# A change to a kernel

A Trainium2 kernel in raw Bass. Each change is traced through the code before it is run; then its result is given, and at the end why.

## The inputs

From the reference program:

~~~python
D_MODEL = 1024
BATCH = 1
SEQ = 256
DEPTH = 2
DEC_BATCH = 1
DEC_SEQ = 256
PAST_LEN = 128
SSD_EXPAND = 2
D_INNER = SSD_EXPAND * D_MODEL
SSD_HEAD_DIM = 64
SSD_HEADS = D_INNER // SSD_HEAD_DIM
SSD_GROUPS = 8
SSD_STATE = 128
SSD_CHUNK = 128
D_CONV = 5
GN = SSD_GROUPS * SSD_STATE
CONV_DIM = D_INNER + 2 * GN
ATTN_HEAD_DIM = 64
HEADS_PER_GROUP = 8
DILATION_GROUPS = ((128, 1), (512, 4), (2048, 16))
ATTN_HEADS = HEADS_PER_GROUP * len(DILATION_GROUPS)
ATTN_WIDTH = ATTN_HEADS * ATTN_HEAD_DIM
ATTN_OUT_WIDTH = HEADS_PER_GROUP * ATTN_HEAD_DIM
REL_BUCKETS = 32
REL_MAX_DISTANCE = 1024
PEER_HEADS = 8
PEER_N_KEYS = 128
PEER_EXPERTS = PEER_N_KEYS * PEER_N_KEYS
PEER_KEY_DIM = 256
PEER_HALF = PEER_KEY_DIM // 2
PEER_TOPK = 16
PEER_TOKEN_BLOCK = 128
RMS_EPS = 1e-6
OFF_XBC = D_INNER
OFF_DT = OFF_XBC + CONV_DIM
OFF_Q = OFF_DT + 2 * SSD_HEADS
OFF_K = OFF_Q + ATTN_WIDTH
OFF_V = OFF_K + ATTN_WIDTH
OFF_GATE = OFF_V + ATTN_WIDTH
_drawn_inputs = setup_inputs
def setup_inputs(seed: int = 0) -> dict:
    key = jax.random.key(seed)
    ks = jax.random.split(key, 24)
    f32 = jnp.float32
    nrm = lambda k, shape, scale: jax.random.normal(k, shape, f32) * scale
    dt0 = jnp.exp(jax.random.uniform(ks[7], (DEPTH, 2, SSD_HEADS), f32, np.log(1e-3), np.log(1e-1)))
    return {
        'x_prompt': nrm(ks[0], (BATCH, SEQ, D_MODEL), 1.0),
        'x_sample': nrm(ks[1], (DEC_BATCH, DEC_SEQ, D_MODEL), 1.0),
        'rel_bias': nrm(ks[2], (REL_BUCKETS, ATTN_HEADS), 0.5),
        'norm1_w': 1.0 + nrm(ks[3], (DEPTH, D_MODEL), 0.05),
        'w_in': nrm(ks[4], (DEPTH, D_MODEL, IN_COLS), D_MODEL ** -0.5),
        'conv_w': nrm(ks[5], (DEPTH, D_CONV, CONV_DIM), D_CONV ** -0.5),
        'conv_b': nrm(ks[6], (DEPTH, CONV_DIM), 0.01),
        'A_log': jnp.log(jax.random.uniform(ks[8], (DEPTH, 2, SSD_HEADS), f32, 1.0, 16.0)),
        'dt_bias': dt0 + jnp.log(-jnp.expm1(-dt0)),
        'D_skip': 1.0 + nrm(ks[9], (DEPTH, SSD_HEADS), 0.1),
        'ssd_norm_w': 1.0 + nrm(ks[10], (DEPTH, D_INNER), 0.05),
        'w_ssd_out': nrm(ks[11], (DEPTH, D_INNER, D_MODEL), D_INNER ** -0.5),
        'w_attn_out': nrm(ks[12], (DEPTH, ATTN_OUT_WIDTH, D_MODEL), ATTN_OUT_WIDTH ** -0.5),
        'w_out': nrm(ks[13], (DEPTH, D_MODEL, D_MODEL), D_MODEL ** -0.5),
        'norm2_w': 1.0 + nrm(ks[14], (DEPTH, D_MODEL), 0.05),
        'w_query': nrm(ks[15], (DEPTH, D_MODEL, PEER_HEADS * PEER_KEY_DIM), D_MODEL ** -0.5),
        'sub_keys': nrm(ks[16], (DEPTH, 2, PEER_N_KEYS, PEER_HALF), PEER_HALF ** -0.5),
        'expert_u': nrm(ks[17], (DEPTH, PEER_EXPERTS, D_MODEL), D_MODEL ** -0.5),
        'expert_v': nrm(ks[18], (DEPTH, PEER_EXPERTS, D_MODEL), PEER_HEADS ** -0.5),
        'final_norm_w': 1.0 + nrm(ks[19], (D_MODEL,), 0.05),
    }
def setup_inputs(seed=0):
    import zlib
    import numpy as np
    out = dict(_drawn_inputs(seed))
    spreads = {}
    factors = {}
    for name, (base, spread) in spreads.items():
        noise = np.random.default_rng([zlib.crc32(name.encode()), seed]).standard_normal(out[name].shape)
        drawn = base * np.exp(spread * noise) if base else spread * noise
        out[name] = __import__('jax').numpy.asarray(drawn.astype(out[name].dtype))
    for name, factor in factors.items():
        out[name] = (out[name] * factor).astype(out[name].dtype)
    return out
~~~

## The kernel

This version passes the check below. Parts that the changes do not touch are left out, as marked.

~~~python
from contextlib import ExitStack
import numpy as np
import concourse.bass as bass
from concourse import mybir
F32 = mybir.dt.float32
BF16 = mybir.dt.bfloat16
U32 = mybir.dt.uint32
U16 = mybir.dt.uint16
ALU = mybir.AluOpType
ACT = mybir.ActivationFunctionType
AX = mybir.AxisListType.X
P = 128
D = 1024
KD = D // P
SEQ = 256
# ... lines 16 to 20 left out
GROUPS = 8
RH = 4
HD = 64
SSD_HEADS = 32
# ... lines 25 to 27 left out
NG = 3
# ... lines 29 to 47 left out
NEG = -1e30
# ... lines 49 to 62 left out
DIAGS = 5
# ... lines 64 to 97 left out
def place(name, i=0, f=0.0):
    return AT[name] + EACH[name] * (i + f)
# ... lines 100 to 111 left out
PW_DTB = PW_CONV + GROUPS * 32
# ... lines 113 to 116 left out
C_ID, C_LE, C_GE, C_ONE, C_MF, C_MB, C_I16 = 0, 128, 256, 384, 512, 640, 768
CW = C_I16 + 16
RW = 2 * SEQ
BW = SEQ + P
# ... lines 121 to 127 left out
def constants():
# ... lines 129 to 134 left out
    c[:, C_MF:C_MF + P] = np.where(i[None, :] >= i[:, None], 0.0, NEG)
    c[:, C_MB:C_MB + P] = np.where(i[None, :] <= i[:, None], 0.0, NEG)
    c[:, C_I16:C_I16 + 16] = np.arange(16)
    return c
def bias_constants():
    d = np.arange(RW) - (SEQ - 1)
    hot = (t5_bucket(d)[None, :] == np.arange(REL_BUCKETS)[:, None]).astype(np.float32)
    mask = np.full((NG * 8, RW), NEG, np.float32)
    for g, (win, dil) in enumerate(WINDOWS):
        ok = (d % dil == 0) & (np.abs(d // dil) <= (win // 2) // dil)
        mask[g * 8:(g + 1) * 8, ok] = 0.0
    out = np.zeros((56, RW), np.float32)
    out[0:32] = hot
    out[32:56] = mask
# ... lines 149 to 151 left out
        self.sem, self.per_pass = sem, per_pass
    def at(self, m, n):
        return m * self.per_pass + n
def spread(ap, axis, n):
    s = ap.unsqueeze(axis)
    shape = list(s.shape)
    shape[axis] = n
    return s.broadcast_to(shape)
# ... lines 160 to 167 left out
def build(nc, x_prompt, x_sample, consts, biases, rel, par, w_ssd, w_att, w_mrg, w_out, w_qry, w_uv,
          w_n2, w_final, y_prompt, y_sample):
    with ExitStack() as ctx:
        def sb(name, shape, dt=F32):
            return ctx.enter_context(nc.sbuf_tensor(name, shape, dt))
        def sem(name):
# ... lines 174 to 180 stand in the diff
        sums = ctx.enter_context(nc.psum_tensor("sums", [P, 2, 512], F32))
        def pb(i, n=512):
            return banks[:, i, 0:n]
        def pb2(i):
# ... lines 185 to 191 left out
        cst = sb("cst", [P, CW])
# ... lines 193 to 206 left out
        ident = cst[:, C_ID:C_ID + P]
        le = cst[:, C_LE:C_LE + P]
        ge = cst[:, C_GE:C_GE + P]
        ones = cst[:, C_ONE:C_ONE + P]
        WORDS = 10768
        arena = sb("arena", [P, WORDS])
        used = [0]
        def cut(*shape, dt=F32):
            n = 1
            for s in shape:
                n *= s
            words = n if dt in (F32, U32) else (n + 1) // 2
            o = used[0]
            used[0] += words
            assert used[0] <= WORDS, used[0]
            v = arena[:, o:o + words]
            if dt is not F32:
                v = v.bitcast(dt)
            if len(shape) > 1:
                names = " ".join(f"d{i}" for i in range(len(shape)))
                v = v.rearrange(f"p ({names}) -> p {names}", **{f"d{i}": s for i, s in enumerate(shape)})
            return v
        xn = [cut(D) for _ in range(2)]
        used[0] = 0
        sc = cut(2, 2 * PH * P)
        junk = cut(D)
        n2b = cut(D)
        after_n = used[0]
# ... lines 235 to 241 stand in the diff
        E = cut(RH, 6 * P)
        Eb = E.rearrange("p r (k c) -> p r k c", c=P)
        cxb1 = [cut(SEQ) for _ in range(2)]
        late_room = used[0]
        zs1 = cut(2, SEQ)
        y3 = cut(2, SEQ)
        sq = cut(2, SEQ)
        sqsum = cut(2, SEQ)
        while_heads = used[0]
        CBs = cut(2 * SEQ)
        cxa = [cut(SEQ) for _ in range(2)]
        cxb = [[cut(SEQ) for _ in range(2)], cxb1]
        zs = [cut(2, SEQ), zs1]
        spare = used[0]
# ... lines 256 to 262 stand in the diff
        qk = [cut(SEQ) for _ in range(6)]
        vtok = cut(2, 3 * P)
        Pm = cut(4, 3 * SEQ)
        PTt = [cut(6 * SEQ) for _ in range(2)]
        mx, nm, den, rden = (cut(4) for _ in range(4))
        assert used[0] >= while_heads
        BM = cut(6, BW)
        used[0] = 0
        mT = cut(8, SEQ)
        sg = [[cut(SEQ) for _ in range(2)] for _ in range(2)]
        t1, t2 = cut(SEQ), cut(SEQ)
        def routing_room(whole):
            at = [0]
            def part(*shape, dt=F32):
# ... lines 277 to 282 left out
                v = v if dt is F32 else v.bitcast(dt)
# ... lines 284 to 286 left out
                return v.rearrange(f"p ({names}) -> p {names}", **{f"d{i}": s for i, s in enumerate(shape)})
# ... lines 288 to 294 left out
        used[0] = while_heads
        v16x16 = [cut(4 * SLOTS_T), late_keys[:, :]]
        work = [cut(4 * SLOTS_T), late_keys[:, :]]
# ... lines 298 to 303 left out
        used[0] = spare
        ij = cut(2, SLOTS_T, dt=BF16)
        Ge = cut(PH, TOPK)
        gsum = cut(PH)
        grec = cut(PH)
        qT = [yT[:, n, :] for n in range(2 * PH)]
        used[0] = 0
        fin = [cut(D) for _ in range(2)]
        used[0] = 4 * D
        fjunk = cut(D)
        wfin = cut(D)
        w_in = [sem(f"w_in{j}") for j in range(RING)]
        unit = count("unit", NU)
# ... lines 317 to 319 left out
        n_ss, n_ms, n_sqrt, n_rs, n_xn, n_xn1, n_tr, hT_ok = (count(n, k) for n, k in (
            ("n_ss", 4), ("n_ms", 2), ("n_sqrt", 2), ("n_rs", 2), ("n_xn", 2), ("n_xn1", 2), ("n_tr", 8), ("hT_ok", 8)))
        dt_mm, dt_ax, dt_u, dt_w, dt_ln, dt_a, dt_c, dt_l, dt_cs, dt_T = (count(n, k) for n, k in (
# ... lines 323 to 330 stand in the diff
            ("sq_ok", 1), ("y_ok", 2), ("sq_sum", 1)))
        r_mm, r_ms, r_sq, r_ok = (count(n, 1) for n in ("r_mm", "r_ms", "r_sq", "r_ok"))
        bm_in = count("bm_in", 16 * 4)
        p_ev, vt_mm, vt_ok, s_mm, s_v, s_nm, p_x, p_r, p_f, t_mm, t_ev, o_mm, o_ok = (count(n, 4 * k) for n, k in (
            ("p_ev", 6), ("vt_mm", 1), ("vt_ok", 2), ("s_mm", 4), ("s_v", 4), ("s_nm", 4), ("p_x", 4), ("p_r", 1),
            ("p_f", 4), ("t_mm", 6), ("t_ev", 6), ("o_mm", 1), ("o_ok", 1)))
        sg_ok, m_v, mT_ok = count("sg_ok", 16), count("m_v", 24), count("mT_ok", 8)
        out_mm, x_mid, n2_in = count("out_mm", 1), count("x_mid", 2), count("n2_in", 16)
        q_ev, q_s, q_sv = count("q_ev", 16), count("q_s", PH), count("q_sv", PH)
        k_v, i_ok, s_d, s_e, s_v2 = (sem(n) for n in ("k_v", "i_ok", "s_d", "s_e", "s_v2"))
        xn_ok = count("xn_ok", 2)
        g_in = [sem(f"g_in{n}") for n in range(NB)]
        u_done, g_ge, g_w, d_ok, v_pe, v_dve = (sem(n) for n in ("u_done", "g_ge", "g_w", "d_ok", "v_pe", "v_dve"))
        x_add = count("x_add", 2)
# ... lines 345 to 361 left out
        def _(sp):
            sp.dma_start(cst[:, :], consts).then_inc(cst_in, 16)
# ... lines 364 to 366 left out
            def load(m, u):
# ... lines 368 to 374 left out
                src = {"ssd": lambda: w_ssd[l, i, j], "att": lambda: w_att[l, i, j], "mrg": lambda: w_mrg[l, i, j],
                       "out": lambda: w_out[l, j], "qry": lambda: w_qry[l, j]}[name]()
                cols = 512 if name == "mrg" and j == 4 else UNIT
                sp.dma_start(ring_of(u)[:, 0:cols], src[:, 0:cols]).then_inc(w_in[s], 16)
            for m in range(PASSES):
                for n, u in enumerate(UNITS):
# ... lines 381 to 384 left out
            for s, dst in enumerate((y_prompt, y_sample)):
# ... lines 386 to 392 left out
        def _(pool):
# ... lines 394 to 396 left out
            for hp in range(4):
                for j in range(2):
                    src = bass.AP(tensor=r_dram.tensor, offset=(2 * hp + j) * RW + P - 1, ap=[[8 * RW, NG], [-1, P], [1, BW]])
# ... lines 400 to 420 stand in the diff
                pool.wait_ge(m_ok.sem, m_ok.at(m, 2 * GROUPS))
                pool.wait_ge(bias_out, 16 * 8)
                bias_tiles(0)
# ... lines 424 to 441 left out
            def tick(p, k):
                n = p * SLOTS_P + k
                if n == 0:
                    for first in range(AHEAD):
                        gather(first)
# ... lines 447 to 455 left out
        def _(pe):
# ... lines 457 to 459 left out
            def project(m, name, i, j, out, rhs, start=True, stop=True, k0=0, n=KD):
                w = ring_of((name, i, j))
                loaded(pe, m, (name, i, j))
                for k in range(n):
                    mm = pe.matmul(out, w[:, k * P:(k + 1) * P], rhs[:, k0 + k, :], start=start and k == 0,
                                   stop=stop and k == n - 1)
                mm.then_inc(unit.sem, 1)
            def mixer(m):
                def norm(w):
                    for t in range(2):
# ... lines 470 to 473 left out
                        for half in range(2):
                            for k in range(4):
                                kk = 4 * half + k
                                mm = pe.transpose(pb(2 * t + half)[:, k * P:(k + 1) * P], xn[t][:, kk * P:(kk + 1) * P], ident)
                            mm.then_inc(n_tr.sem, 1)
# ... lines 479 to 486 left out
                for t in range(2):
                    for k in range(KD):
                        mm = pe.matmul(pb(4)[:, t * 64:(t + 1) * 64], hT[:, k, t * P:(t + 1) * P],
                                       pr[:, PW_WDT + 64 * k:PW_WDT + 64 * (k + 1)], start=(k == 0), stop=(k == KD - 1))
                mm.then_inc(dt_mm.sem, 1)
                def decay_sums():
                    pe.wait_ge(dt_a.sem, dt_a.at(m, 1))
                    for d, tri in ((0, le), (1, ge)):
                        first, second = (0, 1) if d == 0 else (1, 0)
                        cols = slice(32 * d, 32 * d + 32)
                        for t, parts in ((first, [(tri, first)]), (second, [(ones, first), (tri, second)])):
                            for n, (tile, src) in enumerate(parts):
                                pe.matmul(pb(4)[:, t * 64 + 32 * d:t * 64 + 32 * d + 32], tile, da[:, src, cols],
                                          start=(n == 0), stop=(n == len(parts) - 1))
                    for d, tri in ((0, le), (1, ge)):
                        first, second = (0, 1) if d == 0 else (1, 0)
                        cols = slice(32 * d, 32 * d + 32)
                        for t, parts in ((first, [(tri, first)]), (second, [(ones, first), (tri, second)])):
                            for n, (tile, src) in enumerate(parts):
# ... lines 506 to 511 stand in the diff
                        pe.wait_ge(y_v.sem, y_v.at(m, 2 * g))
                    else:
                        pe.wait_ge(dt_T.sem, dt_T.at(m, 2))
                    for q in range(2):
                        for si in range(2):
                            for r in (2 * q, 2 * q + 1):
                                mm = pe.matmul(pb(4)[64 * (r % 2):64 * (r % 2) + 64, q * SEQ:(q + 1) * SEQ],
                                               xtok[:, si, r * HD:(r + 1) * HD],
                                               E[:, r, P + si * SEQ:P + (si + 1) * SEQ], start=(si == 0), stop=(si == 1))
                    mm.then_inc(y_mm.sem, 1)
                for g in range(GROUPS):
                    for j in range(6):
                        if g:
                            if j == 0:
                                pe.wait_ge(cb_ev.sem, cb_ev.at(m, g))
                            elif j == 1:
                                pe.wait_ge(xt_ok.sem, xt_ok.at(m, g))
                            elif j < 4:
                                pe.wait_ge(c_ok.sem, c_ok.at(m, 4 * g - 4 + j + 1))
                            elif j == 4:
                                pe.wait_ge(z_s.sem, z_s.at(m, g))
# ... lines 533 to 538 stand in the diff
                    yield place("ssd", g, 0.93)
                    pe.wait_ge(c_s.sem, c_s.at(m, 4 * g + 2))
                    for si in range(2):
                        mm = pe.matmul(pb(0)[:, si * SEQ:(si + 1) * SEQ], cxa[0][:, si * P:(si + 1) * P], cxa[1],
                                       start=True, stop=True)
                    mm.then_inc(cb_mm.sem, 1)
                    pe.wait_ge(c_s.sem, c_s.at(m, 4 * g + 4))
                    for t in range(2):
                        for i in range(2):
                            mm = pe.transpose(pb(1)[:, t * SEQ + i * P:t * SEQ + (i + 1) * P],
                                              cxb[g % 2][i][:, t * P:(t + 1) * P], ident)
                    mm.then_inc(xt_mm.sem, 1)
                    yield place("ssd", g, 1.0)
                for hp in range(4):
                    for u in range(6):
                        if hp == 0:
                            if u == 0:
                                pe.wait_ge(cb_ev.sem, cb_ev.at(m, GROUPS))
                            elif u == 1:
                                pe.wait_ge(xt_ok.sem, xt_ok.at(m, GROUPS))
                            elif u == 4:
                                pe.wait_ge(y_v.sem, y_v.at(m, 2 * GROUPS))
                            elif u == 5:
                                pe.wait_ge(z_s.sem, z_s.at(m, GROUPS))
                        elif u < 4:
                            pe.wait_ge(t_ev.sem, t_ev.at(m, 6 * hp - 6 + (5, 6, 3, 4)[u]))
                        elif u == 4:
                            pe.wait_ge(o_ok.sem, o_ok.at(m, hp))
# ... lines 567 to 573 stand in the diff
                    def scores(qt):
                        if qt == 0:
                            pe.wait_ge(p_ev.sem, p_ev.at(m, 6 * hp + 6))
                        else:
                            pe.wait_ge(s_v.sem, s_v.at(m, 4 * hp + 2))
                        for g in range(NG):
                            for j in range(2):
                                hd = slice(64 * j, 64 * j + 64)
                                mm = pe.matmul(pb2(2 + 2 * j)[:, g * SEQ:(g + 1) * SEQ], qk[2 * g][hd, qt * P:(qt + 1) * P],
                                               qk[2 * g + 1][hd, :], start=True, stop=True)
                                if g == NG - 1:
                                    mm.then_inc(s_mm.sem, 1)
                    def values_of(t):
                        first = ("att", hp, 6)
# ... lines 588 to 590 left out
                        w = ring_all[:, SLOT[first] * UNIT:(SLOT[first] + 3) * UNIT]
                        for k in range(KD):
                            mm = pe.matmul(pb(t, 3 * P), hT[:, k, t * P:(t + 1) * P], w[:, k * 3 * P:(k + 1) * 3 * P],
                                           start=(k == 0), stop=(k == KD - 1))
                        if t == 0:
                            mm.then_inc(vt_mm.sem, 1)
                        else:
                            mm.then_inc(unit.sem, 3)
# ... lines 599 to 606 left out
                    if hp == 0:
                        pe.wait_ge(s_v.sem, s_v.at(m, 4))
                        pe.wait_ge(sq_sum.sem, sq_sum.at(m, GROUPS))
                        for i in range(2):
                            mm = pe.matmul(pb(5, SEQ), ones, sqsum[:, i, :], start=(i == 0), stop=(i == 1))
                        mm.then_inc(r_mm.sem, 1)
                    for n in range(6):
# ... lines 614 to 617 left out
                        elif n >= 4:
                            pe.wait_ge(t_ev.sem, t_ev.at(m, 6 * hp + n - 3))
                        for q in range(4):
                            gk, qt = 2 * mm3 + q // 2, q % 2
                            mm = pe.transpose(pb((0, 1, 2, 3, 0, 1)[n])[:, q * P:(q + 1) * P],
                                              Pm[:, 2 * qt + j, gk * P:(gk + 1) * P], ident)
                        mm.then_inc(t_mm.sem, 1)
                    yield place("att", hp, 0.88)
                    pe.wait_ge(t_ev.sem, t_ev.at(m, 6 * hp + 6))
                    for gk in range(6):
                        g, kt = gk // 2, gk % 2
                        for j in range(2):
                            mm = pe.matmul(pb(4)[64 * j:64 * j + 64, 0:SEQ], vtok[:, kt, g * P + 64 * j:g * P + 64 * j + 64],
                                           PTt[j][:, gk * SEQ:(gk + 1) * SEQ], start=(gk == 0), stop=(gk == 5))
                    mm.then_inc(o_mm.sem, 1)
# ... lines 633 to 635 left out
                pe.wait_ge(y_ok.sem, y_ok.at(m, 2 * GROUPS))
                for c in range(8):
                    def free(o):
# ... lines 639 to 644 left out
                        elif o % 6 == 4:
# ... lines 646 to 660 left out
                for k in range(KD):
# ... lines 662 to 664 left out
                    for t in range(2):
                        for nh in range(2):
                            mm = pe.matmul(pb(2 + 2 * t + nh), mT[:, k, t * P:(t + 1) * P], ring_of(u)[:, nh * 512:(nh + 1) * 512],
                                           start=k == 0, stop=k == KD - 1)
                            if k == KD - 1 and t == 0 and nh:
                                mm.then_inc(out_mm.sem, 1)
                    mm.then_inc(unit.sem, 1)
# ... lines 672 to 675 left out
                def key_scores(h):
# ... lines 677 to 679 left out
                    for t in range(2):
                        for s in range(2):
                            mm = pe.matmul(pb(4 + h % 2)[:, t * 2 * P + s * P:t * 2 * P + (s + 1) * P],
                                           qT[2 * h + s][:, t * P:(t + 1) * P], pr[:, PW_KEYS + s * P:PW_KEYS + (s + 1) * P],
                                           start=True, stop=True)
                    mm.then_inc(q_s.sem, 1)
# ... lines 686 to 693 left out
            def tick(p, k):
                for q in sums_after(k):
# ... lines 696 to 704 left out
                    for h in range(2):
                        mm = pe.matmul(sum_banks(p, t)[:, h, :], diag[e % DIAGS][:, :],
                                       rows[n % NB][:, D + 512 * h:D + 512 * h + 512], start=q == mine[0], stop=q == mine[-1])
                    mm.then_inc(v_pe, 1)
# ... lines 709 to 713 left out
        def _(act):
# ... lines 715 to 720 left out
            def softmax(n):
                m, t, lo, hi = PARTS[n]
                act.wait_ge(s_d, n + 1)
                act.activation(Ge[:, lo:hi], Ge[:, lo:hi], ACT.Exp).then_inc(s_e, 1)
            def mixer(m):
# ... lines 726 to 746 left out
                act.activation(aexp, pr[:, PW_ALOG:PW_ALOG + 64], ACT.Exp).then_inc(dt_u.sem, 1)
                yield place("norm", 0, 0.92)
                act.wait_ge(dt_ax.sem, dt_ax.at(m, 1))
                act.activation(du, dax, ACT.Exp, scale=-1.0).then_inc(dt_u.sem, 1)
                act.wait_ge(dt_w.sem, dt_w.at(m, 1))
# ... lines 752 to 766 stand in the diff
                        act.wait_ge(sq_sum.sem, sq_sum.at(m, g))
                    act.activation(sq, y3, ACT.Square).then_inc(sq_ok.sem, 1)
                    if m and g == 4:
                        act.wait_ge(s_v2, 3 * part_of(m - 1, SLOTS_T) + 3)
                    for i in range(2):
# ... lines 772 to 790 stand in the diff
                    yield place("ssd", g, 0.81)
                    for j in range(4):
                        act.wait_ge(c_ok.sem, c_ok.at(m, 4 * g + j + 1))
                        act.activation(conv_out(g, j), conv_out(g, j), ACT.Silu).then_inc(c_s.sem, 1)
                    if g >= 2:
                        act.wait_ge(y3_ok.sem, y3_ok.at(m, g - 1))
                    act.wait_ge(unit.sem, used_up(m, "ssd", g, 5))
                    act.activation(zs[g % 2], pb(5).rearrange("p (i t) -> p i t", i=2), ACT.Silu).then_inc(z_s.sem, 1)
                    yield place("ssd", g, 0.97)
                    act.wait_ge(cb_mm.sem, cb_mm.at(m, g + 1))
                    if g:
                        act.wait_ge(m_ok.sem, m_ok.at(m, 2 * g))
                    act.activation(CBs, pb(0), ACT.Copy).then_inc(cb_ev.sem, 1)
                    act.wait_ge(xt_mm.sem, xt_mm.at(m, g + 1))
                    act.activation(xtok, pb(1).rearrange("p (t c) -> p t c", t=2), ACT.Copy).then_inc(xt_ok.sem, 1)
# ... lines 806 to 819 stand in the diff
                            after_heads(GROUPS - 1)
                    if hp == 1:
                        act.wait_ge(r_ms.sem, r_ms.at(m, 1))
# ... lines 823 to 827 left out
                    for c in range(4):
                        act.wait_ge(s_nm.sem, s_nm.at(m, 4 * hp + c + 1))
                        act.activation(Pm[:, c, :], Pm[:, c, :], ACT.Exp, bias=nm[:, c:c + 1],
                                       accum_out=den[:, c:c + 1]).then_inc(p_x.sem, 1)
                    yield place("att", hp, 0.8)
                    act.wait_ge(unit.sem, used_up(m, "att", hp, 8))
# ... lines 834 to 870 left out
            def tick(p, k):
# ... lines 872 to 883 left out
                for q in (k - 1, k):
                    if sum_on_pe(p, q):
# ... lines 886 to 889 left out
                        act.activation(diag[e % DIAGS][:, :], ident, ACT.Copy, scale=wgt[:, q:q + 1]).then_inc(d_ok, 1)
# ... lines 891 to 907 left out
        def _(v):
            v.wait_ge(cst_in, 16)
            v.tensor_copy(iota16[:, :], cst[:, C_I16:C_I16 + 16]).then_inc(iota_ok, 1)
            v.wait_ge(rel_in, 48)
            v.wait_ge(rel_mm, 1)
            v.tensor_tensor(row_rel[0:NG * 8], pb(0)[0:NG * 8, :], mask_rel[0:NG * 8], ALU.add).then_inc(row_ok, 1)
            v.wait_ge(iota_ok, 1)
            v.wait_ge(x_in, 16)
            def best16(at, src, val, pos):
                def step(n, ins):
                    ins.then_inc(k_v, 1)
# ... lines 919 to 940 left out
            def route(n, piece):
# ... lines 942 to 946 left out
                def link(ins):
                    steps[0] += 1
                    ins.then_inc(k_v, 1)
# ... lines 950 to 980 left out
                elif piece == 1:
                    link(v.tensor_copy(iint[:, :, ks], ij[:, :, ks]))
                    for n in range(4):
                        ins = v.tensor_scalar(bits[:, n, :, ks], iint[:, :, ks], 1 << n, None, ALU.bitwise_and)
# ... lines 985 to 995 left out
                else:
                    link(v.tensor_scalar(row[t][:, ks], idh[t][:, 0, ks], float(P), float(l * EXPERTS), ALU.mult, ALU.add))
                    v.tensor_tensor(idx[:, 2 * b + t, ks], row[t][:, ks], idh[t][:, 1, ks], ALU.add).then_inc(i_ok, 1)
                    if n:
                        v.wait_ge(s_v2, 3 * n)
                    v.tensor_tensor(Ge[:, hs], cvh[:, hs], spread(cvh[:, hs, 0], 2, TOPK), ALU.subtract).then_inc(s_d, 1)
            def gates(n):
# ... lines 1003 to 1005 left out
                v.tensor_reduce(gsum[:, hs], Ge[:, hs], AX, ALU.add).then_inc(s_v2, 1)
# ... lines 1007 to 1009 left out
                v.tensor_tensor(gate[:, 2 * (m % 2) + t, ks].rearrange("p (h k) -> p h k", h=hi - lo), Ge[:, hs],
                                spread(grec[:, hs], 2, TOPK), ALU.mult).then_inc(s_v2, 1)
            def mixer(m):
                l, b = m // 2, m % 2
                def norm(w, name):
                    yield place(name, 0, 0.2)
                    v.wait_ge(n_ss.sem, n_ss.at(m, 2 * w + 2))
                    v.tensor_scalar(stat[:, 4:6], stat[:, 0:2], 1.0 / D, EPS, ALU.mult, ALU.add).then_inc(n_ms.sem, 1)
# ... lines 1018 to 1023 left out
                    for n in range(4):
# ... lines 1025 to 1027 left out
                        v.tensor_tensor(hT[:, 4 * half:4 * half + 4, t * P:(t + 1) * P],
                                        pb(n).rearrange("p (k t) -> p k t", k=4),
                                        spread(pr[:, o:o + 4], 2, P), ALU.mult).then_inc(hT_ok.sem, 1)
# ... lines 1031 to 1036 left out
                def link(ins):
                    step[0] += 1
                    ins.then_inc(dt_v.sem, 1)
                    v.wait_ge(dt_v.sem, dt_v.at(m, step[0]))
                link(v.tensor_tensor(dr0, pb(4, P).rearrange("p (t h) -> p t h", t=2),
                                     spread(pr[:, PW_DTB:PW_DTB + 64], 1, 2), ALU.add))
                v.scalar_tensor_tensor(out=dax, in0=dr0, scalar=-1.0, in1=dr0, op0=ALU.mult, op1=ALU.max).then_inc(dt_ax.sem, 1)
                v.wait_ge(dt_u.sem, dt_u.at(m, 2))
                v.tensor_scalar(dw, du, 1.0, None, ALU.add).then_inc(dt_w.sem, 1)
                v.wait_ge(dt_w.sem, dt_w.at(m, 1))
                link(v.tensor_scalar(dd, dw, -1.0, None, ALU.add))
                link(v.tensor_scalar(dz, dd, 0.0, None, ALU.is_equal))
                link(v.tensor_tensor(dd, dd, dz, ALU.add))
# ... lines 1050 to 1052 left out
                link(v.tensor_tensor(dd, dd, dz, ALU.add))
                link(v.tensor_tensor(dd, dd, du, ALU.mult))
                v.scalar_tensor_tensor(out=dtv, in0=dr0, scalar=0.0, in1=dd, op0=ALU.max, op1=ALU.add).then_inc(dt_v.sem, 1)
                v.wait_ge(dt_v.sem, dt_v.at(m, 9))
                v.scalar_tensor_tensor(out=da, in0=dtv, scalar=-1.0, in1=spread(aexp, 1, 2),
                                       op0=ALU.mult, op1=ALU.mult).then_inc(dt_a.sem, 1)
                v.tensor_scalar(dtc, dtv, 1e-37, None, ALU.max).then_inc(dt_c.sem, 1)
                def conv(g, j):
                    v.wait_ge(c_acc.sem, c_acc.at(m, 4 * g + j + 1))
                    for q, k in enumerate((0, 1, 3, 4)):
# ... lines 1063 to 1065 left out
                        col = PW_CONV + g * 32 + 8 * j + k
                        ins = v.scalar_tensor_tensor(out=acc, in0=pb(j)[:, lo + o:lo + o + w], scalar=pr[:, col:col + 1], in1=acc,
                                                     op0=ALU.mult, op1=ALU.add)
                        if q < 3:
                            ins.then_inc(c_tap.sem, 1)
# ... lines 1071 to 1083 stand in the diff
                    v.tensor_tensor(own, own, Eb[:, :, 0:6:5, :], ALU.add).then_inc(added.sem, 1)
                    v.wait_ge(added.sem, added.at(m, g + 1))
                    v.wait_ge(cb_ev.sem, cb_ev.at(m, g + 1))
                    for q in range(2):
                        both = E[:, 2 * q:2 * q + 2, P:5 * P]
                        v.tensor_tensor(both, both, spread(CBs, 1, 2), ALU.mult).then_inc(m_ok.sem, 1)
                def after_heads(g):
                    v.wait_ge(y_mm.sem, y_mm.at(m, g + 1))
                    if g:
                        v.wait_ge(y_ok.sem, y_ok.at(m, 2 * g))
                    for i in range(2):
                        q = PW_CONV + g * 32 + 8 * (2 + i) + 6
                        v.scalar_tensor_tensor(out=y3[:, i, :], in0=cxb[g % 2][i], scalar=pr[:, q:q + 1],
                                               in1=pb(4)[:, i * SEQ:(i + 1) * SEQ], op0=ALU.mult, op1=ALU.add).then_inc(y_v.sem, 1)
                    v.wait_ge(y_v.sem, y_v.at(m, 2 * g + 2))
                    v.wait_ge(z_s.sem, z_s.at(m, g + 1))
                    v.tensor_tensor(y3, y3, zs[g % 2], ALU.mult).then_inc(y3_ok.sem, 1)
                def squares(g):
                    v.wait_ge(sq_ok.sem, sq_ok.at(m, g + 1))
                    if g:
                        v.wait_ge(sq_sum.sem, sq_sum.at(m, g))
                        v.tensor_tensor(sqsum, sqsum, sq, ALU.add).then_inc(sq_sum.sem, 1)
                    else:
                        v.tensor_copy(sqsum, sq).then_inc(sq_sum.sem, 1)
                for g in range(GROUPS):
                    if g:
                        yield place("ssd", g, 0.07)
# ... lines 1111 to 1120 stand in the diff
                        if g == 0 and j == 2:
                            yield place("ssd", g, 0.47)
                            v.wait_ge(dt_cs.sem, dt_cs.at(m, 1))
                            v.wait_ge(dt_l.sem, dt_l.at(m, 1))
                            v.scalar_tensor_tensor(out=bneg, in0=pb(4, P).rearrange("p (t h) -> p t h", t=2), scalar=-1.0,
                                                   in1=lndt, op0=ALU.mult, op1=ALU.add).then_inc(dt_T.sem, 1)
                            v.tensor_copy(aT[0:64], pb(4)[0:64, 256:512]).then_inc(dt_T.sem, 1)
# ... lines 1128 to 1140 stand in the diff
                yield place("att", 0, 0.43)
                squares(GROUPS - 1)
                for hp in range(4):
                    yield place("att", hp, 0.53)
# ... lines 1145 to 1147 left out
                    else:
                        v.wait_ge(sq_sum.sem, sq_sum.at(m, GROUPS))
                    for c in range(4):
# ... lines 1151 to 1153 left out
                        v.tensor_tensor_reduce(Pm[:, c, :].rearrange("p (g k) -> p g k", g=NG),
                                               pb2(2 + 2 * j)[:, 0:3 * SEQ].rearrange("p (g k) -> p g k", g=NG), near,
                                               1.0, -3e38, ALU.add, ALU.max, mx[:, c:c + 1]).then_inc(s_v.sem, 1)
# ... lines 1157 to 1166 left out
                    if hp == 0:
                        yield place("att", hp, 0.95)
                        v.wait_ge(r_mm.sem, r_mm.at(m, 1))
                        v.tensor_scalar(rstdB[:, :], pb(5, SEQ), 1.0 / D_INNER, EPS, ALU.mult, ALU.add).then_inc(r_ms.sem, 1)
                    if hp == 1:
                        v.wait_ge(r_sq.sem, r_sq.at(m, 1))
                        v.reciprocal(rstdB[:, :], rstdB[:, :]).then_inc(r_ok.sem, 1)
                        v.wait_ge(y_ok.sem, y_ok.at(m, 2 * GROUPS))
                for c in range(8):
# ... lines 1176 to 1191 left out
                    v.tensor_tensor(mT[:, c, :], t1, t2, ALU.add).then_inc(mT_ok.sem, 1)
                yield place("out", 0, 0.98)
                for t in range(2):
# ... lines 1195 to 1199 left out
                    v.tensor_tensor(xo, xo, pb2(2 + 2 * t), ALU.add).then_inc(x_mid.sem, 1)
# ... lines 1201 to 1225 left out
            def add_sums(p, t):
# ... lines 1227 to 1231 left out
                v.tensor_tensor(xo, xo, sum_banks(p, t).rearrange("p b d -> p (b d)"), ALU.add).then_inc(x_add.sem, 1)
            def tick(p, k):
# ... lines 1234 to 1239 left out
                v.tensor_tensor_reduce(u, u, xn2[:, (n // SLOTS_T) % 3, :], 1.0, 0.0, ALU.mult, ALU.add, hid[:, k:k + 1]).then_inc(u_done, 1)
                for q in sums_after(k):
# ... lines 1242 to 1248 left out
                    v.scalar_tensor_tensor(out=xo, in0=rows[before % NB][:, D:], scalar=wgt[:, q:q + 1], in1=xo,
                                           op0=ALU.mult, op1=ALU.add).then_inc(v_dve, 1)
# ... lines 1251 to 1254 left out
            def final(s, t):
                n = 2 * s + t
                v.wait_ge(f_ss, n + 1)
                v.tensor_scalar(stat[:, 20 + n:21 + n], stat[:, 16 + n:17 + n], 1.0 / D, EPS, ALU.mult, ALU.add).then_inc(f_v, 1)
# ... lines 1259 to 1289 left out
        att = np.zeros((4, 9, P, UNIT), np.float32)
        for hp in range(4):
# ... lines 1292 to 1343 left out
~~~

## The check

Each version is built for the chip and then run in the instruction-level simulator with its race detector on. The run must end, and the outputs must be finite and agree with the reference within bounds. A version can fail by a data race, a semaphore race, a deadlock, NaN or inf, wrong values, a read of memory that it has not written, or a refusal by the build. The simulator fills memory that was never written with NaN and refuses most reads of bytes that still belong to an earlier tile.

## Change 1, to the kernel above

~~~diff
--- before.py
+++ after.py
@@ -174,7 +174,6 @@
             return ctx.enter_context(nc.semaphore(name))
         def count(name, per_pass):
             return Count(sem(name), per_pass)
-        a_dram = nc.dram_tensor("a_rows", [2, SSD_HEADS, SEQ], F32).ap()
         r_dram = nc.dram_tensor("bias_rows", [NG * 8, RW], F32).ap()
         bias_dram = nc.dram_tensor("bias_tiles", [4, P, 6, BW], F32).ap()
         banks = ctx.enter_context(nc.psum_tensor("banks", [P, 6, 512], F32))
@@ -235,7 +234,8 @@
         first = rows[NB - 1]
         rel_w, hot_rel, mask_rel, row_rel = first[:, 3 * RW:3 * RW + NG * 8], first[:, 0:RW], first[:, RW:2 * RW], first[:, 2 * RW:3 * RW]
         used[0] = 0
-        aBC = cut(2, RH, SEQ)
+        aT = cut(SEQ)
+        used[0] = 2 * RH * SEQ
         bneg = cut(2, 64)
         xtok = cut(2, 2 * P)
         decays = used[0]
@@ -256,7 +256,6 @@
         used[0] = decays
         dr0, dax, du, dw, dln, dd, dz, da, dtv, dtc, lndt = (cut(2, 64) for _ in range(11))
         aexp = cut(64)
-        aT = cut(SEQ)
         def conv_out(g, j):
             return cxa[j] if j < 2 else cxb[g % 2][j - 2]
         used[0] = 0
@@ -323,8 +322,8 @@
             ("dt_mm", 1), ("dt_ax", 1), ("dt_u", 2), ("dt_w", 1), ("dt_ln", 1), ("dt_a", 1), ("dt_c", 1), ("dt_l", 1),
             ("dt_cs", 1), ("dt_T", 2)))
         dt_v = count("dt_v", 9)
-        aT_out, bc_in = count("aT_out", 16), count("bc_in", 16 * GROUPS)
-        masked, ex, added, m_ok = (count(n, k * GROUPS) for n, k in (("masked", 2), ("ex", 4), ("added", 1), ("m_ok", 2)))
+        bc_mm, bc_far = count("bc_mm", 4 * GROUPS), count("bc_far", 4 * GROUPS)
+        masked, ex, added, m_ok = (count(n, k * GROUPS) for n, k in (("masked", 4), ("ex", 4), ("added", 1), ("m_ok", 2)))
         c_acc, c_tap, c_ok, c_s = (count(n, k * GROUPS) for n, k in (("c_acc", 4), ("c_tap", 12), ("c_ok", 4), ("c_s", 4)))
         z_s, cb_mm, cb_ev, xt_mm, xt_ok, y_mm, y_v, y3_ok, sq_ok, y_ok, sq_sum = (count(n, k * GROUPS) for n, k in (
             ("z_s", 1), ("cb_mm", 1), ("cb_ev", 1), ("xt_mm", 1), ("xt_ok", 1), ("y_mm", 1), ("y_v", 2), ("y3_ok", 1),
@@ -400,21 +399,6 @@
                     dst = bias_dram[hp, :, 3 * j:3 * j + 3, :].rearrange("q g k -> g q k")
                     pool.dma_start(dst, src).then_inc(bias_out, 16)
             def mixer(m):
-                def decay_rows(g):
-                    src = spread(a_dram[:, g * RH:(g + 1) * RH, :].rearrange("d h t -> d (h t)"), 0, P)
-                    pool.dma_start(aBC.rearrange("p d h t -> p d (h t)"), src).then_inc(bc_in.sem, 16)
-                yield place("ssd", 0, 0.5)
-                pool.wait_ge(dt_T.sem, dt_T.at(m, 2))
-                if m:
-                    pool.wait_ge(bc_in.sem, bc_in.at(m, 0))
-                pool.dma_start(a_dram.rearrange("d h t -> (d h) t"), aT[0:64]).then_inc(aT_out.sem, 16)
-                yield place("ssd", 0, 0.65)
-                pool.wait_ge(aT_out.sem, aT_out.at(m, 16))
-                decay_rows(0)
-                for g in range(1, GROUPS):
-                    yield place("ssd", g, 0.4)
-                    pool.wait_ge(ex.sem, ex.at(m, 4 * g))
-                    decay_rows(g)
                 def bias_tiles(hp):
                     pool.dma_start(BM, bias_dram[hp]).then_inc(bm_in.sem, 16)
                 yield place("att", 0, 0.22)
@@ -506,6 +490,18 @@
                                 mm = pe.matmul(pb(4)[32 * d:32 * d + 32, 256 + t * P:256 + (t + 1) * P], da[:, src, cols], tile,
                                                start=(n == 0), stop=(n == len(parts) - 1))
                     mm.then_inc(dt_cs.sem, 1)
+                def decay_rows(g, c):
+                    if c:
+                        pe.wait_ge(bc_far.sem, bc_far.at(m, 4 * g + c))
+                    elif g:
+                        pe.wait_ge(y_v.sem, y_v.at(m, 2 * g))
+                    else:
+                        pe.wait_ge(dt_T.sem, dt_T.at(m, 2))
+                    for i in range(2):
+                        at = 32 * (c // 2) + RH * g + 2 * (c % 2) + i
+                        mm = pe.matmul(pb(4)[:, i * SEQ:(i + 1) * SEQ], ident[0:64, at:at + 1].broadcast_to([64, P]), aT[0:64],
+                                       start=True, stop=True)
+                    mm.then_inc(bc_mm.sem, 1)
                 def heads(g):
                     pe.wait_ge(m_ok.sem, m_ok.at(m, 2 * g + 2))
                     if g:
@@ -533,6 +529,8 @@
                         project(m, "ssd", g, j, pb(j, SEQ) if j < 4 else pb(5)[:, (j - 4) * SEQ:(j - 3) * SEQ], hT)
                         if g == 0 and j == 2:
                             decay_sums()
+                        if g and j < 4:
+                            decay_rows(g - 1, j)
                         yield place("ssd", g, 0.133 * (j + 1))
                     if g:
                         heads(g - 1)
@@ -567,7 +565,11 @@
                         else:
                             pe.wait_ge(s_v.sem, s_v.at(m, 4 * hp))
                             pe.wait_ge(r_ms.sem, r_ms.at(m, 1))
+                        if hp == 0 and u == 0:
+                            decay_rows(GROUPS - 1, 0)
                         project(m, "att", hp, u, pb(u, SEQ), hT)
+                        if hp == 0 and u < 3:
+                            decay_rows(GROUPS - 1, u + 1)
                         yield place("att", hp, 0.077 * (u + 1))
                         if hp == 0 and u == 3:
                             heads(GROUPS - 1)
@@ -752,15 +754,20 @@
                 act.activation(dln, dw, ACT.Ln).then_inc(dt_ln.sem, 1)
                 act.wait_ge(dt_c.sem, dt_c.at(m, 1))
                 act.activation(lndt, dtc, ACT.Ln).then_inc(dt_l.sem, 1)
-                def exps(g, rs):
-                    act.wait_ge(masked.sem, masked.at(m, 2 * g + 2))
+                def exps(g, c):
+                    d, rs = c // 2, (2 * (c % 2), 2 * (c % 2) + 1)
+                    rows_of = pb(4).rearrange("p (r t) -> p r t", r=2)
+                    act.wait_ge(masked.sem, masked.at(m, 4 * g + c + 1))
+                    for i, r in enumerate(rs):
+                        col = 32 * d + RH * g + r
+                        k, si, src = ((2, 0, rows_of[:, i, P:]), (3, 1, rows_of[:, i, 0:P]))[d]
+                        ins = act.activation(Eb[:, r, k, :], src, ACT.Exp, bias=bneg[:, si, col:col + 1])
+                    ins.then_inc(bc_far.sem, 1)
                     for r in rs:
-                        for k, d, si, src in ((1, 0, 0, None), (2, 0, 0, aBC[:, 0, r, P:2 * P]), (5, 0, 1, None),
-                                              (3, 1, 1, aBC[:, 1, r, 0:P]), (4, 1, 1, None), (0, 1, 0, None)):
-                            col = 32 * d + RH * g + r
-                            ins = act.activation(Eb[:, r, k, :], Eb[:, r, k, :] if src is None else src, ACT.Exp,
-                                                 bias=bneg[:, si, col:col + 1])
-                        ins.then_inc(ex.sem, 1)
+                        col = 32 * d + RH * g + r
+                        for k, si in (((1, 0), (5, 1)), ((4, 1), (0, 0)))[d]:
+                            ins = act.activation(Eb[:, r, k, :], Eb[:, r, k, :], ACT.Exp, bias=bneg[:, si, col:col + 1])
+                    ins.then_inc(ex.sem, 1)
                 def after_heads(g):
                     act.wait_ge(y3_ok.sem, y3_ok.at(m, g + 1))
                     if g:
@@ -772,19 +779,17 @@
                         o = PW_CONV + g * 32 + 8 * (2 + i) + 7
                         act.activation(yT[:, 2 * g + i, :], y3[:, i, :], ACT.Copy, scale=pr[:, o:o + 1]).then_inc(y_ok.sem, 1)
                 for g in range(GROUPS):
-                    if g:
-                        yield place("ssd", g, 0.05)
-                        exps(g - 1, (0, 1))
                     for j in range(4):
                         o = PW_CONV + g * 32 + 8 * j
                         yield place("ssd", g, 0.133 * (j + 1) + 0.01)
-                        if g and j == 1:
-                            exps(g - 1, (2, 3))
                         act.wait_ge(unit.sem, used_up(m, "ssd", g, j))
                         if j >= 2 and g >= 2:
                             act.wait_ge(y_v.sem, y_v.at(m, 2 * g - 2))
                         act.activation(conv_out(g, j), pb(j, SEQ), ACT.Identity, bias=pr[:, o + 5:o + 6],
                                        scale=pr[:, o + 2:o + 3]).then_inc(c_acc.sem, 1)
+                        if g:
+                            yield place("ssd", g, 0.133 * (j + 1) + 0.05)
+                            exps(g - 1, j)
                     if m and g == LATE_STEPS - 1:
                         yield place("ssd", g, 0.64)
                         softmax(part_of(m - 1, SLOTS_T))
@@ -806,14 +811,15 @@
                     yield place("ssd", g, 1.02)
                     if g:
                         after_heads(g - 1)
-                yield place("att", 0, 0.05)
-                exps(GROUPS - 1, range(4))
                 for hp in range(4):
                     for u in range(6):
+                        if hp == 0 and u < 4:
+                            yield place("att", 0, 0.077 * u + 0.04)
+                            exps(GROUPS - 1, u)
                         yield place("att", hp, 0.077 * (u + 1) + 0.01)
                         act.wait_ge(unit.sem, used_up(m, "att", hp, u))
                         if hp == 0 and u == 0:
-                            act.wait_ge(ex.sem, ex.at(m, 4 * GROUPS))
+                            act.wait_ge(y_mm.sem, y_mm.at(m, GROUPS - 1))
                         act.activation(qk[u], pb(u, SEQ), ACT.Copy, scale=HD ** -0.5 if u % 2 == 0 else 1.0).then_inc(p_ev.sem, 1)
                         if hp == 0 and u == 3:
                             yield place("att", 0, 0.37)
@@ -1071,13 +1077,12 @@
                             v.wait_ge(c_tap.sem, c_tap.at(m, 12 * g + 3 * j + q + 1))
                         else:
                             ins.then_inc(c_ok.sem, 1)
-                def mask(g):
-                    v.wait_ge(bc_in.sem, bc_in.at(m, 16 * (g + 1)))
-                    if g:
-                        v.wait_ge(y_mm.sem, y_mm.at(m, g))
-                    for d, first, c in ((0, 1, C_MF), (1, 0, C_MB)):
-                        v.tensor_tensor(Eb[:, :, first:first + 5:4, :], aBC[:, d].rearrange("p r (k c) -> p r k c", c=P),
-                                        spread(spread(cst[:, c:c + P], 1, 2), 1, RH), ALU.add).then_inc(masked.sem, 1)
+                def mask(g, c):
+                    first, tri = ((1, C_MF), (0, C_MB))[c // 2]
+                    r = 2 * (c % 2)
+                    v.wait_ge(bc_mm.sem, bc_mm.at(m, 4 * g + c + 1))
+                    v.tensor_tensor(Eb[:, r:r + 2, first:first + 5:4, :], pb(4).rearrange("p (r k c) -> p r k c", r=2, c=P),
+                                    spread(spread(cst[:, tri:tri + P], 1, 2), 1, 2), ALU.add).then_inc(masked.sem, 1)
                 def weigh(g):
                     v.wait_ge(ex.sem, ex.at(m, 4 * g + 4))
                     own = Eb[:, :, 1:5:3, :]
@@ -1111,10 +1116,11 @@
                         if g >= 2:
                             squares(g - 2)
                     for j in range(4):
+                        yield place("ssd", g, 0.133 * (j + 1) + 0.03)
+                        if g:
+                            mask(g - 1, j)
                         yield place("ssd", g, 0.133 * (j + 1) + 0.08)
                         conv(g, j)
-                        if g and j == 2:
-                            weigh(g - 1)
                         if m and g < LATE_STEPS:
                             for n in LATE_PIECES[4 * g + j]:
                                 route(part_of(m - 1, SLOTS_T), n)
@@ -1128,13 +1134,18 @@
                     if m and g == LATE_STEPS - 1:
                         yield place("ssd", g, 0.66)
                         gates(part_of(m - 1, SLOTS_T))
+                    if g:
+                        yield place("ssd", g, 0.67)
+                        weigh(g - 1)
                     yield place("ssd", g, 0.95)
                     if g:
                         after_heads(g - 1)
-                    mask(g)
-                yield place("att", 0, 0.05)
+                yield place("att", 0, 0.02)
                 squares(GROUPS - 2)
-                yield place("att", 0, 0.22)
+                for c in range(4):
+                    yield place("att", 0, 0.077 * c + 0.03)
+                    mask(GROUPS - 1, c)
+                yield place("att", 0, 0.3)
                 weigh(GROUPS - 1)
                 yield place("att", 0, 0.33)
                 after_heads(GROUPS - 1)
~~~

### Trace

1. Hunks in order.
 - `a_dram` removed.
 - `aBC` (2048 words at 0) becomes `aT` (256 words at 0), and the cursor is then set to 2048.
 - The old `aT` after `aexp` is gone.
 - Semaphores `aT_out`, `bc_in` become `bc_mm`, `bc_far` (4 per group), and `masked` goes from 2 to 4 per group.
 - The pool DMA blocks are removed.
 - PE gains `decay_rows(g, c)`, writing bank 4, called in groups 1..7 after projects 0..3 and in att hp 0.
 - ACT `exps` is now per chunk and reads bank 4. The guard before `qk[0]` changes from `ex` 32 to `y_mm` 7.
 - DVE `mask` is per chunk and reads bank 4. `weigh` moves to 0.67.

2. Removed waits. With the pool block go the waits on `dt_T`, `bc_in`, `aT_out` and `ex` on that queue. They guarded only the `a_dram` and `aBC` transfers. The printed `bc_in` waits in `mask` go too, so no printed line names a dead semaphore.

3. Operands of the new matmul. Stationary is `ident[0:64, at:at+1].broadcast_to([64, P])`, K=64 by 128 columns with step 0; moving is `aT[0:64]`, 64 by 256; output is 128 partitions by 256 fp32. Index `at` for g=0, c=0 is 0 and 1. For g=3, c=2 it is 32+12 = 44 and 45. For g=7, c=3 it is 32+28+2+1 = 63 at the top. Two outputs of 256 columns fill 512, one bank exactly. Each starts and stops alone, so clearing the bits of the bank loses no partial sum. The result is row `at` on all partitions, which is what the DMA broadcast gave.

4. Who owns bank 4 when a chunk is written? For g=0, c=0 the wait is `dt_T` 2, after DVE has read both halves for `bneg` and `aT`. For g=3, c=0 it is `y_v` 6, meaning `after_heads(2)` has read the head output. For c>0 it is `bc_far` 4g+c. ACT increments that after its two far reads, and ACT began them only past `masked` 4g+c+1, so DVE has read the chunk too. ACT and DVE therefore never share the bank, and PE overwrites only after both. `heads(g)` needs `m_ok` 2g+2, behind `weigh` and `ex` 4g+4, behind all four `bc_far`. Bank 4 is clean.

5. `mask` lost its `y_mm` wait: can it overwrite E while `heads(g-1)` reads it? `bc_mm` for chunk 0 of g follows PE's `y_v` 2g wait, which follows DVE's `y_mm` g wait in `after_heads(g-1)`. The order is carried through. At g=0, E covers `dr0`..`aexp`. DVE's earlier waits on `dt_l` and `dt_cs` cover ACT's read of `dtc` and PE's reads of `da`.

6. E coverage. Chunk c=0 masks blocks 1 and 5 for r 0,1; c=1 does the same for r 2,3; c=2,3 do blocks 0 and 4. ACT writes block 2 for d=0 and block 3 for d=1. All six blocks are filled for every r. The bias choices match the old tuple: block 1 si 0, 5 si 1, 4 si 1, 0 si 0. `ex` reaches 4 per group, as `weigh` expects.

7. Progress, group 3. PE: project 0, chunk 0 of g=2, project 1, chunk 1 awaiting `bc_far` 9. DVE masks chunk 0 before `conv(3,0)`, and ACT issues `c_acc` for j=0 and then `exps(2,0)`, which needs `masked` 9. Nothing in that chain waits on a later PE item. `weigh(2)` at 0.67 needs `cb_ev` 3, given in group 2. `heads(2)` follows. No cycle.

8. Life of `aT`. It is written once per pass at g=0, j=2 and must hold until the last `decay_rows(7, 3)`. At the start, `xn[0]` lies there too. PE's transposes precede `dt_cs` on its queue, and matmuls complete in program order, so DVE's write is after those reads.

9. At the other end: what else lies at words 0..255? After `conv_out` the layout does `used[0] = 0` and then `qk = [cut(SEQ) for _ in range(6)]`. So `qk[0]` occupies words 0..255, exactly `aT`. When is `qk[0]` written relative to the reads of group 7?
 - PE at att hp 0: `decay_rows(7, 0)`, project u=0 (increments `unit`), `decay_rows(7, 1)`, project u=1, `decay_rows(7, 2)`, project u=2, `decay_rows(7, 3)`.
 - ACT: `exps(7, 0)` at 0.04, then at 0.087 waits `used_up(att,0,0)` and `y_mm` 7, and writes `qk[0]`; then `exps(7, 1)` at 0.117, `qk[1]`, and so on.

10. Does the new guard hold that write back? `y_mm.at(m, GROUPS - 1)` is 7, that is `heads(6)`, which PE finished in group 7 of the ssd loop, before any group 7 decay row. The unit wait is met by project u=0, which is before `decay_rows(7, 1)` on PE. PE's only wait in `decay_rows(7, 1)` is `bc_far` 29, given by `exps(7, 0)`, before ACT's `qk[0]` write. So PE's read of `aT[0:64]` and ACT's write of `qk[0]` on all 128 partitions are unordered in either direction. The old guard `ex` 32 held the `qk[0]` write back in the old order. No other printed wait lies between.

11. It goes further than a narrow window. `decay_rows(7, 2)` waits `bc_far` 30, from `exps(7, 1)`, issued by ACT after the `qk[0]` write. It and `decay_rows(7, 3)` therefore always read scaled query values in place of the decay sums for the backward direction of group 7. Wrong values or an overflowing `Exp` would follow if the run went on.

12. The remaining att items. PE's projections into banks 2 and 3 follow `y_v` 14, which DVE gives after `conv(7,3)`. `bneg` at 2048..2175 lies under `vtok`, beyond `qk`'s 1536 words; its last read is `exps(7, 3)`. The copies into `vtok` are left out, though values come after the six projections. The arena total does not grow.

13. Weighing. The unordered pair `aT` read against `qk[0]` write exists on every schedule in the first pass, and the detector meets it at `decay_rows(7, 1)`. The certain stale reads of chunks 2 and 3 come after it, and any wrong output comes only at the end. Forecast: a data race in SBUF, with wrong values behind it.

Verdict before the run: it fails with a data race (chance of passing: 4 in 100).

### Result

The version failed with a data race.

~~~text
RaceCondition: Single-core race (core 0)
WRITE(arena) without proper synchronization with prior op READ(arena) which is PE instruction #601, but this WRITE is only synchronized with PE instructions through #599.
Prior Instruction I-6157 :  PE Matmult out=[dt.float32@banks_set+2304:[[3072, 128], [1, 256]]] in=[dt.float32@arena_set:[[10768, 64], [1, 256]], dt.float32@cst_set+31:[[784, 64], [0, 128]]] start_tensor_calc=True stop_tensor_calc=True tile_size=(64, 128) tile_position=(0, 0)  update:S[bc_mm]++1
Current Instruction I-15282 : ACT Activation wait:S[y_mm]>=7 out=[dt.float32@arena_set:[[10768, 128], [1, 256]]] in=[dt.float32@banks_set:[[3072, 128], [1, 256]], 0, 0.125, 0] func=ActivationFunctionType.Copy  update:S[p_ev]++1
~~~

## Trying a fix

Steps 9 to 11 found it: ACT's `qk[0]` write, after `y_mm` 7, meets PE #601, a `decay_rows` read of `aT`. A later guard would deadlock through `bc_far`, so `aT` needs words that `qk` never covers: those under `vtok`, filled after the projections.

~~~diff
--- before.py
+++ after.py
@@ -235,4 +235,5 @@
         rel_w, hot_rel, mask_rel, row_rel = first[:, 3 * RW:3 * RW + NG * 8], first[:, 0:RW], first[:, RW:2 * RW], first[:, 2 * RW:3 * RW]
         used[0] = 0
+        used[0] = 6 * SEQ
         aT = cut(SEQ)
         used[0] = 2 * RH * SEQ
~~~

`aT` moves to words 1536 to 1791, past the 1536 words of `qk` and below `bneg` at 2048, so the arena total stays. `xn[1]` lies there earlier, but PE transposes it before `dt_cs`. `vtok` covers these words later; PE computes its values after `decay_rows(7, 3)`, and the left-out copies likely wait for `vt_mm` or `unit`. The remaining risk is a fault that the first race hid. Chance of passing: 88 in 100.

The patched version passed the check.

The pass bears out the forecast: no conflict shows at words 1536 to 1791, though the patched version was not run on a chip. It cures the fault and gives up nothing of the change. "A later guard would deadlock" is too broad: a wait for `bc_mm` 30 would be met but leave chunks 2 and 3 uncovered; 31 or more would deadlock. That the copies into `vtok` wait for `vt_mm` or `unit` was a guess at left-out lines.

## Why change 1 failed

The rule: a buffer cut over another's words may be written only where the write is ordered after every earlier read of those words; between engines that takes a wait, direct or through a chain, that covers the last reader. It comes from the code and the message. Before the change these words held `aBC`, and `ex` 32 covered its last reader.

A chip is harmed: `decay_rows(7, 2)` waits for `bc_far` 30, which ACT raises after writing `qk[0]`, so it reads query values.

The trace in hindsight. Steps 9 and 10 decided it: the overlap at words 0..255, and `y_mm` 7 with the unit count standing before `decay_rows(7, 1)`. The message confirms both, down to that call.

Step 4 is off by one. The increment that brings `bc_far` to 4g+c comes from `exps(g, c - 1)`, which waits for `masked` 4g+c, not 4g+c+1. `masked` 4g+c+1 needs `bc_mm` 4g+c+1, which PE gives only after that `bc_far`, so the wait as step 4 states it would be a cycle. The handover it argues for holds with the right count.

Step 11's later stale reads by chunks 2 and 3 follow from the printed order; no run shows them. They share the cause, and the patched version does not have them. Step 12 left the guards of the `vtok` write open because the copies are left out. The pass of the patched version, whose `aT` lies under `vtok`, raises no fault there in the simulator, nor at the bank 4 handover of step 4 or in the progress that step 7 argued.

To carry over. When a buffer that was read early becomes an operand read late and moves to overlaid space, list each other buffer cut at those words and check that its first write is ordered after the new last reader. A guard swapped for an earlier count, here `ex` 32 for `y_mm` 7, deserves that check first.
